# A change to a kernel

A Trainium2 kernel in raw Bass. Each change is traced through the code before it is run; then its result is given, and at the end why.

## The inputs

From the reference program:

~~~python
D_MODEL = 1024
BATCH = 1
SEQ = 256
DEPTH = 1
GRID_W = 64
CTX_LEN = 256
EPS = 1e-6
N_MOD = 6
SGU_WIDTH = 1024
SGU_CHUNK = 128
SGU_GROUPS = 8
SGU_GROUP_DIM = SGU_WIDTH // SGU_GROUPS
GLA_HEADS = 4
GLA_KEY_DIM = D_MODEL // 2
GLA_VAL_DIM = D_MODEL
GLA_HEAD_K = GLA_KEY_DIM // GLA_HEADS
GLA_HEAD_V = GLA_VAL_DIM // GLA_HEADS
GLA_RANK = 16
GLA_GATE_NORMALIZER = 16.0
GLA_CHUNK = 64
D_FF = 2816
CONV_K = 3
IN_SPLITS = (SGU_WIDTH, SGU_WIDTH, GLA_KEY_DIM, GLA_VAL_DIM, D_MODEL, D_MODEL, GLA_KEY_DIM, GLA_VAL_DIM, 2 * GLA_RANK)
D_IN = sum(IN_SPLITS)
OFF_KVG = sum(IN_SPLITS[:6])
DEPTH_2 = 2
N_MIXERS = 2
N_META = 16
GDN_HEADS = 8
GDN_HEAD_DIM = 128
GDN_WIDTH = GDN_HEADS * GDN_HEAD_DIM
GDN_CONV = 4
CHUNK = 64
META_PAD = (-N_META) % CHUNK
SC_WIDTH = D_MODEL
SC_CONV = 3
FFN_CONV = 3
N_LAYERS_A = (DEPTH_2 + 1) // 2
N_LAYERS_B = DEPTH_2 // 2
ALPHA = (2.0 * DEPTH_2) ** 0.25
BETA_INIT = (8.0 * DEPTH_2) ** -0.25
LN_EPS = 1e-5
RMS_EPS = 1e-6
L2_EPS = 1e-6
def setup_inputs(seed=0):
    out = dict(first_inputs(seed))
    for name, value in second_inputs(seed + 1).items():
        if name != "x":
            out[name + "_2"] = value
    return out
def setup_inputs(seed=0):
    import zlib
    import numpy as np
    out = dict(_drawn_inputs(seed))
    spreads = {}
    factors = {'c_ctx': 3.712,
     'b_ada': 4.296,
     'sgu_ln_g': 7.745,
     'sgu_ln_b': 64.0,
     'sgu_b': 3.903,
     'gla_b2': 8.0,
     'gla_norm_g': 4.202,
     'ffn_conv_b': 8.0,
     'a_norm_2': 22.965}
    for name, (base, spread) in spreads.items():
        noise = np.random.default_rng([zlib.crc32(name.encode()), seed]).standard_normal(out[name].shape)
        drawn = base * np.exp(spread * noise) if base else spread * noise
        out[name] = __import__('jax').numpy.asarray(drawn.astype(out[name].dtype))
    for name, factor in factors.items():
        out[name] = (out[name] * factor).astype(out[name].dtype)
    return out
~~~

## The kernel

This version passes the check below. Parts that the changes do not touch are left out, as marked.

~~~python
from contextlib import ExitStack
import numpy as np
import concourse.bass as bass
from concourse import mybir
F32 = mybir.dt.float32
F32R = mybir.dt.float32r
I32 = mybir.dt.int32
ALU = mybir.AluOpType
ACT = mybir.ActivationFunctionType
ds = bass.ds
P = 128
D = 1024
KD = D // P
N1 = 256
META = 16
N2 = META + N1
FF = 2816
KF = FF // P
# ... lines 19 to 23 left out
ALPHA = 4.0 ** 0.25
SLOTS = 4
UB = 8
# ... lines 27 to 56 left out
def bass_two_blocks(nc, a, out):
    ctx = ExitStack()
    with ctx:
        base = nc.sbuf_base + (-nc.sbuf_base) % 64
        where = [base]
        def at(name, shape, offset, dt=F32):
            return nc.alloc_sbuf_tensor_at(name, shape, dt, offset=offset)
# ... lines 64 to 71 left out
        w_hi = sb("w_hi", [P, SLOTS, UB, P], F32R)
        w_lo = sb("w_lo", [P, SLOTS, UB, P], F32R)
# ... lines 74 to 83 left out
        mod = sb("mod", [P, 2, 48])
# ... lines 85 to 105 left out
        arena = where[0]
# ... lines 107 to 120 left out
        adaw = [at(f"adaw{i}", [P, 2, D], o_) for i, o_ in enumerate(
            (area_h, area_s, arena + 69632, arena + 77824, arena + 36864, arena + 53248, arena + 61440))]
        sqx = at("sqx", [P, KD, N2], area_h)
        xr = at("xr", [P, KD, N1], arena + 12288)
        rows = at("rows", [P, 3, D], arena)
        sguw = at("sguw", [P, 8, P], area_c)
        wlr = at("wlr", [P, KD, 96], arena + 28672)
        wlr_hi = at("wlr_hi", [P, KD, 96], arena + 28672 + 3072, F32R)
        wlr_lo = at("wlr_lo", [P, KD, 96], arena + 45056, F32R)
        lrs = at("lrs", [96, 2 * N1], arena + 28672 + 6144, F32R)
        w2 = at("w2", [96, 2, HG * DK], arena + 12288)
        w2s = at("w2s", [96, 2, HG * DK], arena + 12288 + 4096, F32R)
        gu = at("gu", [P, KD, N1], area_s)
        vs = at("vs", [P, 2, D], area_h)
        kd = at("kd", [P, HG, 2 * N1], arena + 69632)
        ks = at("ks", [P, HG, 2 * N1], arena + 77824)
        spare_hi = at("spare_hi", [P, KD, 2 * N1], area_a)[:, :, N1:]
        spare_lo = at("spare_lo", [P, KD, 2 * N1], area_a + 16384)[:, :, N1:]
        qd = [at("qd0", [P, HG, N1], arena + 36864), at("qd1", [P, HG, N1], arena + 28672)]
        qs = [at("qs0", [P, HG, N1], arena + 40960), spare_lo[:, 0:HG]]
        ki = [at("ki0", [P, HG, N1], arena + 45056), at("ki1", [P, HG, N1], arena + 32768)]
        sc_full = [at("sc0", [P, 4, N1], arena + 49152), spare_lo[:, HG:]]
        st0, st1 = [], []
        for d in range(2):
            st0.append(at(f"st0{d}", [P, HG, DV], arena + 53248 + 8192 * d))
            st1.append(at(f"st1{d}", [P, HG, DV], arena + 53248 + 8192 * d + 4096))
        osq = at("osq", [P, HG, 2, N1], area_h)
        orstd = at("orstd", [P, HG, N1], arena + 61440)
        def sc(d, blk, hh):
# ... lines 150 to 157 stand in the diff
        vbuf = at("vbuf", [P, 2, N2], off)
        ucv = at("ucv", [P, KD, N2], arena)
        row_move, row_sq, row_std, row_mean = (at(f"row_{n}", [P, N2], off + 8704 + 1088 * i)
                                               for i, n in enumerate(("move", "sq", "std", "mean")))
        cols = at("cols", [P, 4, 4], off + 8704 + 4352)
        conv_d = at("conv_d", [P, 4], off + 8704 + 4352 + 64)
        u_hi = at("u_hi", [P, KD, N2], arena + 8704, F32R)
        u_lo = at("u_lo", [P, KD, N2], arena + 17408, F32R)
        n_hi = at("n_hi", [P, KD, N1 + 2], arena + 61440, F32R)
        n_lo = at("n_lo", [P, KD, N1 + 2], arena + 69696, F32R)
        N2W = N2 + 2
        a2_hi = at("a2_hi", [P, KD, N2W], area_a, F32R)
        a2_lo = at("a2_lo", [P, KD, N2W], area_a + 8768, F32R)
        kr = at("kr", [P, HN, N2], arena)
        sz = at("sz", [P, HN, N2], arena)
        qr = at("qr", [P, HN, N2], arena + 8704)
        ksq = at("ksq", [P, HN, N2], area_s)
        vr = at("vr", [P, HN, N2], area_s)
        on = at("on", [P, HN, N2], area_s)
        CN0 = CHUNKS[0][1]
        N01 = CN0 + P
        cb = [dict(mt=at("mt0", [P, HN, CN0], area_r), tt=at("tt0", [P, HN, CN0], area_r + 512),
                   uu=at("uu0", [P, HN, CN0], area_r + 1024), dd=at("dd0", [P, HN, CN0], area_r + 1536),
                   yy=at("yy0", [P, HN, CN0 // 2], area_a + 17536 + 8192),
                   kdc=at("kdc0", [P, HN, P], area_x), vb=at("vb0", [P, HN, P], area_x + 4096))]
        for c in (1, 2):
            o_ = arena + 17408 + 12288 * (c - 1)
            B = {n: at(f"{n}{c}", [P, HN, P], o_ + 4096 * i) for i, n in enumerate(("mt", "tt", "uu"))}
            B["yy"] = at(f"yy{c}", [P, HN, P // 2], arena + 41984 + 2048 * (c - 1))
            B["dd"] = at(f"dd{c}", [P, HN, P], arena + 46080 + 4096 * (c - 1))
# ... lines 188 to 214 left out
        wba_hi, wba_lo = (at(f"wba_{n}", [P, KD, 40], where_, F32R) for n, where_ in
                          (("hi", small_at[0]), ("lo", small_at[0] + 1280)))
# ... lines 217 to 219 left out
        banks = [ctx.enter_context(nc.psum_tensor(f"bank{i}", [P, 512], F32)) for i in range(8)]
# ... lines 221 to 223 left out
        hi_ready, lo_ready, unit_used, banks_free = sems("hi_ready lo_ready unit_used banks_free")
# ... lines 225 to 270 left out
        LN_FROM = (Z0, B1, B2, B3)
        S_X, S_GU, S_O, S_MERGED, S_N, S_F, S_H, S_ON, S_LN0, S_LN1, S_U, S_LN2 = range(12)
        whole = (a_hi, a_lo)
        whole2 = (a2_hi[:, :, 0:N2], a2_lo[:, :, 0:N2])
        wide2 = (a2_hi, a2_lo)
        half0 = (a_hi[:, :, 0:N1], a_lo[:, :, 0:N1])
        half1 = (a_hi[:, :, N1:], a_lo[:, :, N1:])
        def pair_bank(k):
            return banks[4 + k % 4][:, (k // 4) * N1:(k // 4 + 1) * N1]
        COLS0 = {"up1": 0, "b_cx": 2 * KF, "b_b": 2 * KF + 16, "up2": 2 * KF + 24}
        def gains_and_shifts(i):
            at_ = PV["ln_mix_g" if i in (LN0, LN0 + 2) else "ln_ffn_g"]
            f0 = 8 * ((i - LN0) // 2)
            return pv[:, at_:at_ + 32].rearrange("p (two m) -> p m two", two=2)[:, f0:f0 + KD]
        def out_of(name):
            return TILE0[name] + TILES_OF[name] + 4
        GROUP0, GROUPS = UNIT0["w_v"] + SLOTS, 4
        reset = banks[6][:, :]
        whole_chunks = [banks[7][:, 0:8 * HG].rearrange("p (h c) -> p h c", h=HG), dec[:, 1]]
        TAPS = [8, 2, 2]
        TAPS0 = [0, 8 * KF, 10 * KF]
        def scaled_before(i):
            return 2 * KF * (i - 1) + 2
        def normed_in(k):
            return banks[6 + k % 2][:, 0:N1]
        def new_x(t):
            return banks[5 + t % 3][:, 0:N1]
        r_f = banks[5][:, N1:2 * N1]
        def first_half(i, pair):
# ... lines 300 to 305 stand in the diff
            end = first + (last - first) // 4 * 4
            with engine.Fori(0, (end - first) // 4) as it:
                for r in range(4):
                    step(it * 4 + (first + r), first + r)
            for pair in range(end, last):
                step(pair, pair)
        STAGES = [("masks", (4, 7)), ("ba", (5, 6)), ("rows", (7,)), ("g1", (4, 5)), ("g2", (6, 7)), ("g0", (4,)), ("hk", (6,)),
                  ("kk1", (4, 5)), ("toks_b", (7,)), ("kk2", (6, 7)), ("fI1", (4, 5)), ("fI2", (6, 7))]
        EXTRA = {1: ([("kk0", (5,))], [], [("fI0", (7,))]),
                 2: ([("y0.1", (7,))], [("ty0.1", (7,))], [("f0.1", (7,))]),
                 3: ([("hq", (5,)), ("y0.2", (7,))], [("ty0.2", (7,))],
                     [("f0.2", (7,)), ("kq1", (4, 5)), ("kq2", (6, 7))]),
                 4: ([("y0.3", (7,)), ("ckq", (5,))], [("ty0.3", (7,))],
                     [("f0.3", (7,)), ("kt1", (4, 5)), ("kt2", (6, 7))]),
                 5: ([("bc1", (5,)), ("bc2", (7,))], [], [("kt0", (5, 7))]),
                 6: ([("vt0", (5, 7))], [("vn0", (5, 7))], [])}
        for lv_, (first_, second_, third_) in EXTRA.items():
            STAGES += [(f"y1.{lv_}", (4,)), (f"y2.{lv_}", (6,)), *first_, *second_, (f"ty1.{lv_}", (4,)),
                       (f"ty2.{lv_}", (6,)), (f"f1.{lv_}", (4, 5)), (f"f2.{lv_}", (6, 7)), *third_]
        STAGES += [("s0", (5, 7)), ("vt1", (4, 6)), ("w1", (5, 7)), ("bc0", (4,)), ("bc3", (6,)), ("vn1", (5, 7)), ("vt2", (4, 6)),
                   ("ov0", (4,)), ("s1", (5, 7)), ("ov1", (4, 6)), ("w2", (5, 7)), ("ho01", (4,)), ("vn2", (5, 7)),
                   ("nbA", (5,)), ("nbB", (7,)), ("ov2", (4, 6)), ("nbC", (1,)), ("ho2", (0,)),
                   ("nb2A", (4,)), ("nb2B", (6,))]
        BANKS = dict(STAGES)
        DONE = {name: i + 1 for i, (name, _) in enumerate(STAGES)}
        TURN = {}
        turns = dict.fromkeys(taken, 0)
        for name_, bs_ in STAGES:
            for b_ in bs_:
                TURN[name_, b_] = turns[b_]
                turns[b_] += 1
        def firsts(ap, lv):
            return ap.rearrange("p h (n two b) -> p h n two b", two=2, b=2 ** lv)[:, :, :, 0]
# ... lines 339 to 346 left out
        def _(sp):
# ... lines 348 to 351 left out
            def stream_unit(name, i, s):
                unit(a[name][ds(i, 1)].rearrange("o p k m -> (o p) k m"), s)
# ... lines 354 to 381 left out
            for name, parts in STREAMS:
                if parts is None:
                    with sp.Fori(0, 2) as it:
                        for j in range(4):
                            for b, (k0, kn) in enumerate(DOWN_SPLIT):
                                n = 3 * j + b
                                sp.wait_ge(lo_ready, it * 12 + (u0 + n - 3))
                                unit_src = a[name][ds(it * 4 + j, 1), :, k0:k0 + kn] \
# ... lines 390 to 404 left out
                    continue
                n = sum(TILES_OF[x_] for x_ in parts)
# ... lines 407 to 459 left out
                for it0, it1, moved in pieces:
                    if it0 < it1:
                        with sp.Fori(it0, it1) as it:
                            for s in range(SLOTS):
                                sp.wait_ge(lo_ready, it * 4 + (u0 + s - 3))
                                stream_unit(name, it * 4 + (s + moved), s)
# ... lines 466 to 471 left out
        def _(pool):
# ... lines 473 to 475 left out
            def remainders(u0, u1):
                with pool.Fori(u0 // 4, u1 // 4) as it:
                    for s in range(SLOTS):
                        pool.wait_ge(hi_ready, it * 4 + (s + 1))
                        pool.tensor_tensor(w_lo[:, s], w_raw[:, s], w_hi[:, s].bitcast(F32), ALU.subtract) \
                            .then_inc(lo_ready, 1)
            remainders(0, GROUP0)
            for g in range(GROUPS):
                with pool.Fori(0, KD) as k:
                    pool.wait_ge(block_hi, k + (8 * g + 1))
                    pool.tensor_tensor(w_lo[:, :, ds(k, 1)], w_raw[:, :, ds(k, 1)], w_hi[:, :, ds(k, 1)].bitcast(F32), ALU.subtract) \
# ... lines 487 to 499 left out
        def _(pe):
            mm = nc.tensor.matmul
            def three(dst, pairs):
                n = 0
                last = 3 * len(pairs) - 1
                for (wh, wl), (xh, xl) in pairs:
                    for w_, x_ in ((wh, xh), (wh, xl), (wl, xh)):
                        ins = mm(dst, w_, x_, start=(n == 0), stop=(n == last))
                        n += 1
                return ins
            def begin(cols, ops, split, tiles, beside=None):
                for k in range(KD):
                    pe.wait_ge(split_hi, 8 * split + k + 1)
                    for s in range(tiles):
                        tk = cols[s]
                        mm(banks[s][:, tk], w_hi[:, s, k], ops[0][:, k, tk], start=(k == 0), stop=False)
                        mm(banks[s][:, tk], w_lo[:, s, k], ops[0][:, k, tk], start=False, stop=False)
                    pe.wait_ge(split_ready, 8 * split + k + 1)
                    for s in range(tiles):
                        tk = cols[s]
                        ins = mm(banks[s][:, tk], w_hi[:, s, k], ops[1][:, k, tk], start=False, stop=(k == KD - 1))
# ... lines 521 to 527 left out
            def lin(name, n, ops, split=None, its=None, tiles=None, beside=None, together=0, first=0):
                u0, t0 = UNIT0[name], TILE0[name]
                if together:
# ... lines 531 to 536 left out
                    if not tiles and its is None:
                        lin(name, n, ops, its=(1, TILES_OF[name] // 4), first=first)
                    return
                def tile(it, s):
                    pe.wait_ge(lo_ready, it * 4 + (u0 + s + 1))
                    pe.wait_ge(banks_free, it * 4 + (t0 + s + 1))
                    m = 0
                    for k in range(KD):
                        if s == 0 and split is not None:
                            pe.wait_ge(split_ready, 8 * split + k + 1)
                        for w_, x_ in ((w_hi, ops[0]), (w_hi, ops[1]), (w_lo, ops[0])):
                            ins = mm(banks[s][:, first:n], w_[:, s, k], x_[:, k, first:n], start=(m == 0), stop=(m == 3 * KD - 1))
# ... lines 549 to 554 left out
                with pe.Fori(*(its or (0, TILES_OF[name] // 4))) as it:
                    for s in range(SLOTS):
                        tile(it, s)
            def up(i, n, ops, split, conv0=0, val0=0, norm=None):
                u0, t0 = UNIT0[f"up{i}"], TILE0[f"up{i}"]
                def tile(bank, s, split=None):
                    m = 0
                    tk = (slice(conv0, n), slice(val0, n))[s % 2]
                    for k in range(KD):
                        if split is not None:
                            pe.wait_ge(split_ready, 8 * split + k + 1)
                        for w_, x_ in ((w_hi, ops[0]), (w_hi, ops[1]), (w_lo, ops[0])):
                            ins = mm(banks[bank][:, tk], w_[:, s, k], x_[:, k, tk], start=(m == 0), stop=(m == 3 * KD - 1))
# ... lines 568 to 580 left out
                if norm is None:
                    for t in range(2):
                        pe.wait_ge(lo_ready, u0 + t + 1)
                        pe.wait_ge(banks_free, t0 + t + 1)
                        for k in range(KD):
# ... lines 586 to 589 left out
                            for m, (w_, x_) in enumerate(((w_hi, n_hi), (w_hi, n_lo), (w_lo, n_hi))):
                                ins = mm(banks[t][:, 0:N1 + 2], w_[:, t, k], x_[:, k], start=(k == 0 and m == 0),
                                         stop=(k == KD - 1 and m == 2))
                        ins.then_inc(unit_used, 1)
                    for k in range(KD):
                        pe.wait_ge(split_hi, 8 * split + k + 1)
                        for t in range(2, 5):
                            if k == 0:
                                pe.wait_ge(lo_ready, u0 + t + 1)
                                if t < 4:
                                    pe.wait_ge(banks_free, t0 + t + 1)
                            mm(banks[t][:, 0:n], w_hi[:, t % SLOTS, k], ops[0][:, k], start=(k == 0), stop=False)
                            mm(banks[t][:, 0:n], w_lo[:, t % SLOTS, k], ops[0][:, k], start=False, stop=False)
                        pe.wait_ge(split_ready, 8 * split + k + 1)
                        for t in range(2, 5):
                            ins = mm(banks[t][:, 0:n], w_hi[:, t % SLOTS, k], ops[1][:, k], start=False, stop=(k == KD - 1))
                            if k == KD - 1:
                                ins.then_inc(unit_used, 1)
                    pe.wait_ge(lo_ready, u0 + 6)
                    tile(5, 1)
                    pair_of_tiles(3, 3, True)
                else:
                    for t in range(8):
                        pe.wait_ge(lo_ready, u0 + t + 1)
                        if t < 6:
                            pe.wait_ge(banks_free, t0 + t - 3)
                        else:
                            pe.wait_ge(std_ready, norm + 1)
                        tile(t, t % SLOTS, split if t == 0 else None)
                        if t == 0:
                            statistics(norm)
                pairs(pe, 4, KF, pair_of_tiles)
# ... lines 622 to 628 stand in the diff
                        for b, (k0, kn) in enumerate(DOWN_SPLIT):
                            s = (3 * j + b) % 4
                            pe.wait_ge(lo_ready, it * 12 + (u0 + 3 * j + b + 1))
# ... lines 632 to 639 stand in the diff
            def claim_tile(i, name, t):
                if t < 4:
                    pe.wait_ge(banks_free, TILE0[name] + t + 1)
                elif t == 7:
                    pe.wait_ge(moved, i - LN0 + 1)
            def down_tiles(j, first, tiles):
                i, name = LN0 + 1, f"down{j}"
                u0 = UNIT0[name]
                for t in tiles:
                    claim_tile(i, name, t)
                    m = 0
                    for b, (k0, kn) in enumerate(DOWN_SPLIT):
                        s = (3 * t + b) % 4
                        pe.wait_ge(lo_ready, u0 + 3 * t + b + 1)
                        for k in range(kn):
                            if t == 0:
                                pe.wait_ge(g_ready, KF * j + k0 + k + 1)
                            for w_, x_ in ((w_hi, g_hi), (w_hi, g_lo), (w_lo, g_hi)):
                                ins = mm(banks[t][:, first:N2], w_[:, s, k], x_[:, k0 + k, first:N2],
                                         start=(m == 0), stop=(m == 3 * KF - 1))
                                m += 1
                        ins.then_inc(unit_used, 1)
            def mixer_tiles(i, name, ops, first, tiles, split=None):
                u0 = UNIT0[name]
                for t in tiles:
                    s = t % SLOTS
                    pe.wait_ge(lo_ready, u0 + t + 1)
                    claim_tile(i, name, t)
                    m = 0
                    for k in range(KD):
                        if t == 0 and split is not None:
                            pe.wait_ge(split_ready, 8 * split + k + 1)
                        for w_, x_ in ((w_hi, ops[0]), (w_hi, ops[1]), (w_lo, ops[0])):
                            ins = mm(banks[t][:, first:N2], w_[:, s, k], x_[:, k, first:N2], start=(m == 0), stop=(m == 3 * KD - 1))
# ... lines 674 to 685 left out
            def b_cx_tiles():
                u0, t0 = UNIT0["b_cx"], TILE0["b_cx"]
                for t in range(16):
# ... lines 689 to 691 left out
                    for k in range(KD):
                        if t == 0:
                            pe.wait_ge(split_ready, 8 * S_LN1 + k + 1)
                        for m, (w_, x_) in enumerate(((w_hi, a2_hi), (w_hi, a2_lo), (w_lo, a2_hi))):
                            ins = mm(banks[s][:, B1:N2W], w_[:, s, k], x_[:, k, B1:N2W], start=(k == 0 and m == 0),
# ... lines 697 to 700 left out
            def b_b_tiles():
                u0, t0 = UNIT0["b_b"], TILE0["b_b"]
                for t in range(8):
# ... lines 704 to 709 left out
                    for k in range(KD):
                        for m, (w_, x_) in enumerate(((w_hi, a2_hi), (w_hi, a2_lo), (w_lo, a2_hi))):
                            ins = mm(banks[s][:, B2:N2W], w_[:, s, k], x_[:, k, B2:N2W], start=(k == 0 and m == 0),
# ... lines 713 to 769 left out
            def tile_blocks(s, k0, k1_):
                for k in range(k0, k1_):
                    if s == 0:
                        pe.wait_ge(split_ready, 8 * S_X + k + 1)
                    for i, (w_, x_) in enumerate(((w_hi, a_hi), (w_hi, a_lo), (w_lo, a_hi))):
                        ins = mm(banks[s][:, :], w_[:, s, k], x_[:, k], start=(k == 0 and i == 0), stop=(k == KD - 1 and i == 2))
# ... lines 776 to 783 left out
            for s, k0, k1_ in ((0, 0, 4), (1, 0, 4), (0, 4, 6), (1, 4, 6), (2, 0, 6), (3, 0, 6)):
                if k0 == 0:
# ... lines 786 to 789 left out
                tile_blocks(s, k0, k1_)
                if s == 1 and k0 == 0:
# ... lines 792 to 798 left out
            for k in range(KD):
                for w_, x_ in ((wlr_hi, a_hi), (wlr_hi, a_lo), (wlr_lo, a_hi)):
                    ins = mm(banks[6][0:96, :], w_[:, k], x_[:, k], start=(m == 0), stop=(m == 3 * KD - 1))
# ... lines 802 to 810 left out
            def by_blocks(name, tiles, g, beside=None):
# ... lines 812 to 815 left out
                for k in range(KD):
                    if u0 >= GROUP0:
                        pe.wait_ge(block_lo, 2 * (u0 - GROUP0) + k + 1)
                    for t, b in enumerate(own):
# ... lines 820 to 822 left out
                        for i, (x_, w_) in enumerate(((a_hi, w_hi), (a_lo, w_hi), (a_hi, w_lo))):
                            ins = mm(banks[b][:, :].rearrange("p (u m) -> p u m", u=SLOTS), x_[:, k, tk], w_[:, :, k],
# ... lines 825 to 1005 left out
            def y(c, lv):
# ... lines 1007 to 1012 left out
                for hh in range(HN):
                    if lv == LOG2P - 1:
                        ins = mm(dst[GC:, hh], B["mt"][0:GC, hh, GC:], B["tt"][0:GC, hh, 0:GC], start=True, stop=True)
                        continue
# ... lines 1017 to 1099 left out
            def ba(k):
                if k == 0:
                    pe.wait_ge(wba_split, 1)
                for m, (w_, x_) in enumerate(((wba_hi, a2_hi), (wba_lo, a2_hi), (wba_hi, a2_lo))):
                    ins = mm(banks[5][0:40, 0:N2], w_[:, k], x_[:, k, 0:N2], start=(k == 0 and m == 0), stop=(k == KD - 1 and m == 2))
# ... lines 1105 to 1270 left out
        def _(act):
            act_n = [0]
            def link(ins):
                act_n[0] += 1
                ins.then_inc(act_seq, 1)
                act.wait_ge(act_seq, act_n[0])
            def fn(out_, in_, f, **kw):
                return nc.scalar.activation(out_, in_, f, **kw)
            def round_unit(u, s):
                act.wait_ge(landed[s], u * 4 + 16 - 4 * s)
                fn(w_hi[:, s], w_raw[:, s], ACT.Copy).then_inc(hi_ready, 1)
            def lin(name, evac, its=None, after=None):
                u0 = UNIT0[name]
                with act.Fori(*(its or (0, TILES_OF[name] // 4))) as it:
                    for s in range(SLOTS):
                        act.wait_ge(unit_used, it * 4 + (u0 + s + 1))
                        if evac is not None:
                            evac(it * 4 + s, s)
                        round_unit(it * 4 + (u0 + s + 4), s)
                        if after is not None:
                            after(it * 4 + s)
            def down(i, after, its=(0, 2)):
                u0 = UNIT0[f"down{i}"]
                with act.Fori(*its) as it:
                    for j in range(4):
                        for b in range(3):
                            n = 3 * j + b
                            act.wait_ge(unit_used, it * 12 + (u0 + n + 1))
                            round_unit(it * 12 + (u0 + n + 4), n % SLOTS)
                        if after is not None:
                            after(it * 4 + j)
# ... lines 1302 to 1319 left out
            def square_after(name):
                def after(t):
                    act.wait_ge(banks_free, t + (TILE0[name] + 5))
                    fn(sq[:, ds(t, 1), 0:N1], x[:, ds(t, 1)], ACT.Square).then_inc(sq_ready, 1)
# ... lines 1324 to 1340 left out
            def modulated(j):
                act.wait_ge(xr_ready, 2 * j + 2)
                for k in (2 * j, 2 * j + 1):
                    act.wait_ge(gain_ready, j + 1)
                    for jj, src in enumerate((xr, ctxt)):
                        ins = fn(a_hi[:, k, jj * N1:(jj + 1) * N1], src[:, k], ACT.Identity, scale=gain[:, jj, k:k + 1],
                                 bias=mod[:, jj, k:k + 1])
# ... lines 1348 to 1370 left out
            lin("w_k", lambda t, s: fn(k1[:, ds(t, 1)], banks[s][:, :].unsqueeze(1), ACT.Copy).then_inc(banks_free, 1))
# ... lines 1372 to 1379 left out
            lin("w_q", lambda t, s: fn(q1[:, ds(t, 1)], banks[s][:, 0:N1].unsqueeze(1), ACT.Copy, scale=DK ** -0.5)
# ... lines 1381 to 1383 left out
            def blocks(g, k0, k1_):
                u0 = GROUP0 + SLOTS * g
                for k in range(k0, k1_):
# ... lines 1387 to 1395 left out
                    fn(w_hi[:, :, k], w_raw[:, :, k], ACT.Copy).then_inc(block_hi, 1)
# ... lines 1397 to 1488 left out
            lin("w_ga", lambda t, s: fn(ga[:, ds(t, 1)], banks[s][:, 0:N1].unsqueeze(1), ACT.Sigmoid).then_inc(banks_free, 1))
# ... lines 1490 to 1496 left out
            lin("w_gb", lambda t, s: fn(gb[:, ds(t, 1)], banks[s][:, 0:N1].unsqueeze(1), ACT.Sigmoid).then_inc(banks_free, 1))
# ... lines 1498 to 1515 left out
            fn(n_hi[:, :, N1:], mod[:, 0, 24:32].unsqueeze(2).broadcast_to([P, KD, 2]), ACT.Copy)
# ... lines 1517 to 1527 left out
            for k in range(KD):
                act.wait_ge(normed, k + 1)
                fn(half1[0][:, k], normed_in(k), ACT.Identity, bias=mod[:, 0, 24 + k:25 + k]).then_inc(split_hi, 1)
# ... lines 1531 to 1535 left out
            def ffn(i, n, f, w_center, bias, first=0):
                u0, j0 = UNIT0[f"up{i}"], KF * i
                nc.scalar.preload_act_table(f)
                def centre(pair, p):
# ... lines 1540 to 1545 left out
                    kw = {"scale": pv[:, ds(pair + w_center, 1)]}
                    if bias is not None:
                        kw["bias"] = pv[:, ds(pair + bias, 1)]
# ... lines 1549 to 1551 left out
                def round_g(pair, p):
                    act.wait_ge(glu_done, pair + (j0 + 1))
                    fn(g_hi[:, ds(pair, 1), first:n], banks[banks_of(p)[1]][:, first:n].unsqueeze(1), ACT.Copy).then_inc(g_rounded, 1)
# ... lines 1555 to 1607 left out
            def prefill(c):
                cn = CHUNKS[c][1]
                fn(cb[c]["uu"][0:cn], ident[0:cn, 0:cn].unsqueeze(1).broadcast_to([cn, HN, cn]), ACT.Copy) \
# ... lines 1611 to 1615 left out
            def product_out(c, n):
                cn = CHUNKS[c][1]
                for i, ((heads, src), b) in enumerate(zip(heads_in(f"kk{c}", cn, cn), BANKS[f"kk{c}"])):
# ... lines 1619 to 1647 left out
            for lv in range(1, LOG2P):
                b = 4 if lv <= 4 else 7
                o_ = (lv - 1) % 4 * P
                view = banks[b][:, o_:o_ + P].rearrange("p (n two b) -> p n two b", two=2, b=2 ** lv)[:, :, 0]
# ... lines 1652 to 1906 left out
            def ffn_normed(i, norm, conv0, val0, w_center):
                u0, j0, q0 = UNIT0[f"up{i}"], KF * i, scaled_before(i)
                def columns(pair, p):
                    act.wait_ge(unit_used, pair * 2 + (u0 + 1))
                    b = banks[banks_of(p)[0]]
                    fn(conv_d[:, p % 4:p % 4 + 1], b[:, N2 + 1:N2W], ACT.Copy, scale=taps_sum[:, i - 1, ds(pair, 1)])
                    fn(cols[:, p % 4, 0:1], b[:, N2:N2 + 1], ACT.Copy).then_inc(cols_ready, 1)
                    round_unit(pair * 2 + (u0 + 4), 2 * (p % 2))
                def centre(pair, p):
# ... lines 1916 to 1918 left out
                    fn(cbuf[:, p % 4, val0:N2], banks[banks_of(p)[0]][:, val0:N2], ACT.Identity,
                       scale=pv[:, ds(pair + w_center, 1)]).then_inc(centre_done, 1)
                def round_g(pair, p):
                    act.wait_ge(glu_done, pair + (j0 + 1))
                    fn(g_hi[:, ds(pair, 1), val0:N2], banks[banks_of(p)[1]][:, val0:N2].unsqueeze(1), ACT.Copy) \
# ... lines 1924 to 1957 left out
            def square_h(name, first):
                def after(t):
                    act.wait_ge(banks_free, t + (TILE0[name] + 5))
                    fn(sq[:, ds(t, 1), first:], h[:, ds(t, 1), first:], ACT.Square).then_inc(sq_ready, 1)
# ... lines 1962 to 2021 left out
        def _(dve):
            v = nc.vector
            dve_n = [0]
            def link(ins):
                dve_n[0] += 1
                ins.then_inc(dve_seq, 1)
                dve.wait_ge(dve_seq, dve_n[0])
            def lanes(ap, k):
                return ap.unsqueeze(1).broadcast_to([ap.shape[0], k, ap.shape[-1]])
            def col(name, i):
                return pv[:, PV[name] + i:PV[name] + i + 1]
            def remainder(i, k, ops, src, shift=None, first=0):
                dve.wait_ge(split_hi, k + (8 * i + 1))
                tile = ds(k, 1)
                hi, lo = ops[0][:, tile, first:].bitcast(F32), ops[1][:, tile, first:]
                if shift is None:
                    ins = v.tensor_tensor(lo, src, hi, ALU.subtract)
                else:
                    ins = v.scalar_tensor_tensor(lo, src, shift, hi, ALU.add, ALU.subtract)
# ... lines 2041 to 2067 left out
            gain_base = mod[:, 0, 8:16]
# ... lines 2069 to 2074 left out
            def twice(ap):
                return ap.unsqueeze(2).broadcast_to([P, 2, 2])
            for j in range(4):
                two = slice(2 * j, 2 * j + 2)
                v.tensor_tensor(ctxt[:, two], ctxt[:, two], lanes(r_ctx, 2), ALU.mult).then_inc(xr_ready, 1)
                v.tensor_tensor(xr[:, two], x[:, two], lanes(r_x, 2), ALU.mult).then_inc(xr_ready, 1)
                dve.wait_ge(mod_flipped, j + 1)
                shift_, scale_ = (banks[2 + j % 2][:, 4 * part:4 * part + 4].rearrange("p (k j) -> p k j", j=2) for part in range(2))
                v.tensor_tensor(mod[:, :, two].rearrange("p j k -> p k j"), shift_, twice(b_ada[:, 0, two]), ALU.add)
                link(v.tensor_tensor(scale_, scale_, twice(norm1_g[:, two]), ALU.mult))
                link(v.tensor_tensor(gain[:, 0:2, two].rearrange("p j k -> p k j"), scale_, twice(gain_base[:, two]), ALU.add))
# ... lines 2086 to 2088 left out
                for k in (2 * j, 2 * j + 1):
                    if k:
                        dve.wait_ge(split_ready, 8 * S_X + k)
                    for jj, src in enumerate((xr, ctxt)):
                        ins = v.tensor_scalar(banks[4][:, jj * N1:(jj + 1) * N1], src[:, k], gain[:, jj, k:k + 1],
                                              mod[:, jj, k:k + 1], ALU.mult, ALU.add)
                    ins.then_inc(full_ready, 1)
                    dve.wait_ge(full_ready, k + 1)
                    remainder(S_X, k, whole, banks[4][:, :].unsqueeze(1))
# ... lines 2098 to 2100 left out
            def modulations(p0, p1):
                for p in range(p0, p1):
                    ring = ADA_RING[p]
                    dve.wait_ge(row_in[ring], 16 * ADA_RING[:p + 1].count(ring))
                    for t in range(2):
                        for b in range(2):
                            part = adaw[ring][:, t, b * 512:(b + 1) * 512]
                            ins = v.scalar_tensor_tensor(part, part, 1.0, banks[4 + b][:, :], ALU.mult, ALU.mult,
                                                         accum_out=mod[:, b, 16 + 2 * p + t:17 + 2 * p + t])
# ... lines 2110 to 2149 left out
            def per_chunk(ap, n):
                return ap.rearrange("p h c -> p (h c)").unsqueeze(2).broadcast_to([P, HG * n, GC])
# ... lines 2152 to 2160 left out
            def chunk_factors(d):
# ... lines 2162 to 2171 left out
                v.tensor_tensor(by_chunk(qs[d]), by_chunk(qd[d]), qmul[:, d].unsqueeze(3).broadcast_to([P, HG, 4, GC]), ALU.mult)
# ... lines 2173 to 2215 left out
            link(v.tensor_tensor(mod[:, 0, 16:48], mod[:, 0, 16:48], mod[:, 1, 16:48], ALU.add))
            link(v.tensor_tensor(mod[:, 0, 16:48], mod[:, 0, 16:48], pv[:, PV["b_ada"] + 16:PV["b_ada"] + 48], ALU.add))
            v.scalar_tensor_tensor(gain[:, 2], mod[:, 0, 32:40], 1.0, pv[:, PV["norm2_g"]:PV["norm2_g"] + KD], ALU.add, ALU.mult)
# ... lines 2219 to 2237 left out
            for b in range(4):
                dve.wait_ge(sgu_done, b + 1)
                bias = rows[:, 2].rearrange("p (k t) -> p k t", k=8)[:, b::4].unsqueeze(2).broadcast_to([P, 2, 2, P])
# ... lines 2241 to 2244 left out
                v.tensor_tensor(gu[:, b::4], bank_pair(b), gu[:, b::4], ALU.mult).then_inc(gated, 2)
            dve.wait_ge(banks_free, out_of("w_r"))
            for b in range(4):
                dve.wait_ge(osq_ready, b + 1)
                v.tensor_tensor(bank_pair(b), bank_pair(b), sr[:, b::4], ALU.mult).then_inc(o_gated, 1)
            for k in range(KD):
                remainder(S_GU, k, half1, gu[:, k:k + 1])
            for b in range(2):
                hs = slice(2 * b, 2 * b + 2)
                dve.wait_ge(ostd_ready, b + 1)
                ins = v.reciprocal(orstd[:, hs], orstd[:, hs])
            link(ins)
            for b in range(4):
                dve.wait_ge(o_gated, b + 1)
                v.tensor_tensor(bank_pair(b), bank_pair(b), orstd[:, b // 2::2].unsqueeze(2).broadcast_to([P, 2, 1, N1])
                                .rearrange("p h v t -> p (h v) t"), ALU.mult).then_inc(ob_ready, 1)
            def begin_sum():
                v.memset(part_sum[:], 0.0).then_inc(part_seq, 1)
            def add_to_sum(q, t, s, src):
                if s < 3:
                    dve.wait_ge(part_seq, t + (9 * q + 1))
                    part = part_sum[:, 0:src.shape[-1]].unsqueeze(1)
                    v.tensor_tensor(part, part, src, ALU.add).then_inc(part_seq, 2 if s == 2 else 1)
            def lin(name, take):
                u0 = UNIT0[name]
                with dve.Fori(0, TILES_OF[name] // 4) as it:
                    for s in range(SLOTS):
                        dve.wait_ge(unit_used, it * 4 + (u0 + s + 1))
# ... lines 2273 to 2282 stand in the diff
                                       ALU.mult, ALU.subtract).then_inc(split_ready, 1)
            dve.wait_ge(split_ready, 8 * S_O + 8)
            u0 = UNIT0["w_br_a"]
            for t in range(KD):
                dve.wait_ge(unit_used, u0 + t + 1)
                v.tensor_tensor(pair_bank(t), banks[t % SLOTS][:, 0:N1], ga[:, t], ALU.mult).then_inc(banks_free, 1)
            u0, t0 = UNIT0["w_br_b"], TILE0["w_br_b"]
            for t in range(KD + 1):
                if t < KD:
                    dve.wait_ge(unit_used, u0 + t + 1)
                    v.tensor_tensor(gb[:, t], banks[t % SLOTS][:, 0:N1], gb[:, t], ALU.mult).then_inc(banks_free, 1)
                if t:
                    dve.wait_ge(split_hi, 8 * S_MERGED + t)
                    v.tensor_tensor(half1[1][:, t - 1], pair_bank(t - 1), half1[0][:, t - 1].bitcast(F32), ALU.subtract) \
                        .then_inc(split_ready, 1)
                if t < KD:
                    dve.wait_ge(banks_free, t0 + t + 5)
# ... lines 2300 to 2307 stand in the diff
                begin_sum()
                return take
            def scaled_rest(t):
                dve.wait_ge(split_hi, 8 * S_N + t + 1)
                v.scalar_tensor_tensor(n_lo[:, t, 0:N1], new_x(t), gain[:, 2, t:t + 1], n_hi[:, t, 0:N1].bitcast(F32),
                                       ALU.mult, ALU.subtract).then_inc(split_ready, 1)
            u0 = UNIT0["w_o"]
            grown = banks[4][:, 0:N1]
            dve.wait_ge(split_ready, 8 * S_MERGED + KD)
            v.memset(grown, 0.0).then_inc(part_seq, 1)
            for t in range(KD):
                dve.wait_ge(unit_used, u0 + t + 1)
                if t > 2:
                    dve.wait_ge(split_ready, 8 * S_N + t - 2)
                v.scalar_tensor_tensor(new_x(t), banks[t % SLOTS][:, 0:N1], mod[:, 0, t + 16:t + 17], x[:, t],
                                       ALU.mult, ALU.add).then_inc(banks_free, 1)
                if t == 1:
                    dve.wait_ge(split_hi, 8 * S_N + 1)
                    v.tensor_tensor(n_lo[:, :, N1:], mod[:, 0, 24:32].unsqueeze(2).broadcast_to([P, KD, 2]),
                                    n_hi[:, :, N1:].bitcast(F32), ALU.subtract)
                if t:
                    scaled_rest(t - 1)
                if t % 4 < 3:
                    dve.wait_ge(sq_ready, 8 * RMS_F + t + 1)
                    dve.wait_ge(part_seq, t + 1)
                    v.tensor_tensor(part_sum[:, 0:N1] if t == KD - 2 else grown, grown, sq[:, t, 0:N1], ALU.add) \
                        .then_inc(part_seq, 2 if t % 4 == 2 else 1)
            scaled_rest(KD - 1)
            dve.wait_ge(split_ready, 8 * S_N + KD)
            dve.wait_ge(std_ready, RMS_F + 1)
            link(v.reciprocal(r_f, rstd[:, 0:N1]))
            for k in range(KD + 1):
# ... lines 2340 to 2346 left out
                if k:
                    dve.wait_ge(split_hi, 8 * S_F + k)
                    v.scalar_tensor_tensor(half1[1][:, k - 1], normed_in(k - 1), mod[:, 0, 23 + k:24 + k],
# ... lines 2350 to 2364 left out
            def ffn(i, n, taps, first=0):
                j0, half = KF * i, len(taps) // 2
                def tap(m, pair, p):
                    w, to, frm = taps[m]
                    dst = to(cbuf[:, p % 4, 0:n])
                    v.scalar_tensor_tensor(dst, frm(banks[banks_of(p)[0]][:, 0:n]), pv[:, ds(pair + w, 1)], dst,
# ... lines 2371 to 2375 left out
                def rest(pair, p):
                    dve.wait_ge(g_rounded, pair + (j0 + 1))
                    jj = ds(pair, 1)
                    v.tensor_tensor(g_lo[:, jj, first:n], banks[banks_of(p)[1]][:, first:n].unsqueeze(1),
                                    g_hi[:, jj, first:n].bitcast(F32), ALU.subtract).then_inc(g_ready, 1)
# ... lines 2381 to 2447 left out
            def per_tokens(c, j, heads, n_):
                cn = CHUNKS[c][1]
                return toks[0:cn, c, j, heads].unsqueeze(2).broadcast_to([cn, heads.stop - heads.start, n_])
# ... lines 2451 to 2463 left out
            def key_products(c, exp, filled):
# ... lines 2465 to 2467 left out
                for heads, src, _ in staged(f"kk{c}", cn, cn):
# ... lines 2469 to 2503 left out
            def masked(c, lv):
# ... lines 2505 to 2509 left out
                mask = halves[0:cn, lv - 1, 0:cn // 2].unsqueeze(1).broadcast_to([cn, HN, cn // 2])
# ... lines 2511 to 2520 left out
            def queries(i):
                dve.wait_ge(stage_done, DONE[f"bc{i}"])
                b = BANKS[f"bc{i}"][0]
                two = qr[:, 2 * i:2 * i + 2, CN0:N2]
                v.tensor_tensor(two, two, banks[b][:, :].rearrange("p (h t) -> p h t", h=2), ALU.mult).then_inc(taken[b], 1)
# ... lines 2526 to 2544 left out
            v.tensor_tensor(tok[:, 3, CN0:].rearrange("p (c t) -> p c t", c=2),
                            glast[:, 1:3].unsqueeze(2).broadcast_to([HN, 2, P]),
# ... lines 2547 to 2718 left out
            dve.sem_inc(on_copied, 2)
            factor(1, "ho2", t2)
            for i, (name, heads) in enumerate((("nbA", slice(0, 3)), ("nbB", slice(3, 6)))):
                dve.wait_ge(og01_hi, i + 1)
                rest(early(name, heads), heads, t01).then_inc(taken[BANKS[name][0]], 1)
            both = early("nbC", slice(6, 8))
            scaled(both, slice(6, 8), t01)
            gate_z(both[:, 0:1], slice(6, 7), t01, og01_ready)
            a4 = late("nb2A", slice(0, 4))
            scaled(a4, slice(0, 4), t2)
            gate_z(a4, slice(0, 4), t2, og2_ready)
            dve.wait_ge(og01_hi, 3)
            rest(both[:, 0:1], slice(6, 7), t01)
            b4 = late("nb2B", slice(4, 8))
            scaled(b4, slice(4, 8), t2)
            gate_z(b4[:, 0:3], slice(4, 7), t2, og2_ready)
            dve.wait_ge(split_hi, 8 * S_ON + 4)
            rest(a4, slice(0, 4), t2).then_inc(split_ready, 4)
            dve.wait_ge(split_hi, 8 * S_ON + 7)
            rest(b4[:, 0:3], slice(4, 7), t2).then_inc(split_ready, 3)
            gate_z(both[:, 1:2], slice(7, 8), t01, og01_ready)
            gate_z(b4[:, 3:4], slice(7, 8), t2, og2_ready)
            dve.wait_ge(og01_hi, 4)
            rest(both[:, 1:2], slice(7, 8), t01).then_inc(taken[1], 1)
            dve.wait_ge(split_hi, 8 * S_ON + 8)
            rest(b4[:, 3:4], slice(7, 8), t2).then_inc(split_ready, 1)
            def add_to_h(i, name, units):
                j, u0, t0 = i - LN0, UNIT0[name], TILE0[name]
                tk = slice(LN_FROM[j], N2)
# ... lines 2748 to 2755 stand in the diff
                dve.wait_ge(banks_free, t0 + 1 + 5)
                link(v.tensor_copy(h_sum, h[:, 0, tk]))
                v.tensor_tensor(part_sum[:, tk], h_sum, h[:, 1, tk], ALU.add).then_inc(part_seq, 1)
                add(2)
                add(3)
                dve.wait_ge(banks_free, t0 + 3 + 5)
                dve.wait_ge(mean_ready, 1)
                for k in range(KD):
                    v.scalar_tensor_tensor(h[:, k, tk], q, -4.0 if k < 4 else -4.0 / ALPHA, h[:, k, tk], ALU.mult, ALU.add) \
                        .then_inc(cent_ready, 1)
                dve.wait_ge(cent_ready, 8)
                def add_tile(t):
                    link(v.tensor_tensor(h_sum, h_sum, h[:, t, tk], ALU.add))
                def add_square(t):
                    dve.wait_ge(sq_ready, 8 * i + t + 1)
                    link(v.tensor_tensor(sq_sum, sq_sum, sq[:, t, tk], ALU.add))
                link(v.tensor_copy(h_sum, h[:, 0, tk]))
                dve.wait_ge(sq_ready, 8 * i + 1)
                link(v.tensor_copy(sq_sum, sq[:, 0, tk]))
                for t in range(1, 4):
                    add_tile(t)
                    add_square(t)
                for t in range(4, 8):
                    add(t)
                    if t > 4:
                        if t < 7:
                            add_square(t - 1)
                        else:
# ... lines 2784 to 2818 left out
            def before_norm(i, name, units, split, late):
# ... lines 2820 to 2825 left out
                def add(t):
                    dve.wait_ge(unit_used, u0 + units * (t + 1))
                    return v.scalar_tensor_tensor(bank(t), h[:, t, tk], ALPHA, bank(t), ALU.mult, ALU.add)
                def moved_h(t):
                    ins = v.scalar_tensor_tensor(h[:, t, tk], move, -4.0 / ALPHA, h[:, t, tk], ALU.mult, ALU.add)
# ... lines 2831 to 2917 left out
            def ffn_normed(i, norm, taps, conv0, val0):
# ... lines 2919 to 2935 left out
                def tap(m, pair, p):
                    w, to, frm = taps[m]
                    dst = to(cbuf[:, p % 4, 0:N2])
                    v.scalar_tensor_tensor(dst, frm(banks[banks_of(p)[0]][:, 0:N2]), pv[:, ds(pair + w, 1)], dst,
# ... lines 2940 to 2951 left out
                def rest(pair, p):
                    dve.wait_ge(g_rounded, pair + (j0 + 1))
                    jj = ds(pair, 1)
                    v.tensor_tensor(g_lo[:, jj, val0:N2], val_of(p).unsqueeze(1), g_hi[:, jj, val0:N2].bitcast(F32),
# ... lines 2956 to 3133 left out
~~~

## The check

Each version is built for the chip and then run in the instruction-level simulator with its race detector on. The run must end, and the outputs must be finite and agree with the reference within bounds. A version can fail by a data race, a semaphore race, a deadlock, NaN or inf, wrong values, a read of memory that it has not written, or a refusal by the build. The simulator fills memory that was never written with NaN and refuses most reads of bytes that still belong to an earlier tile.

## Change 1, to the kernel above

~~~diff
--- before.py
+++ after.py
@@ -150,8 +150,8 @@
             return sc_full[d][:, 2 * blk + hh // 2, (hh % 2) * P:(hh % 2 + 1) * P]
         def kt(blk, hh):
             return spare_hi[:, 2 * blk + hh // 2, (hh % 2) * DK:(hh % 2 + 1) * DK]
-        g_hi = at("g_hi", [P, KF, N2], arena, F32R)
-        g_lo = at("g_lo", [P, KF, N2], arena + 23936, F32R)
+        g_parts = at("g_parts", [P, 2, KF, N2], arena, F32R)
+        g_hi, g_lo = g_parts[:, 0], g_parts[:, 1]
         off = arena + 47872
         cbuf = at("cbuf", [P, 4, N2], off)
         gbuf = at("gbuf", [P, 2, N2], off + 6528)
@@ -300,6 +300,8 @@
             return (2 * pair + 1) * (TAPS[i] // 2) + TAPS0[i]
         def convolved(i, pair):
             return (pair + 1) * TAPS[i] + (TAPS0[i] + TAPS[i] // 2 - 1)
+        def product_halves(t):
+            return t < KD - 1
         def banks_of(pair):
             return 2 * (pair % 4), 2 * (pair % 4) + 1
         def pairs(engine, first, last, step):
@@ -622,7 +624,7 @@
             def down(i, n, its=(0, 2), first=0):
                 name = f"down{i}"
                 u0, t0 = UNIT0[name], TILE0[name]
-                with pe.Fori(*its) as it:
+                for it in range(*its):
                     for j in range(4):
                         pe.wait_ge(banks_free, it * 4 + (t0 + j + 1))
                         m = 0
@@ -632,8 +634,18 @@
                             for k in range(kn):
                                 if j == 0:
                                     pe.wait_ge(g_ready, KF * i + k0 + k + 1)
+                                kk = k0 + k
+                                if product_halves(4 * it + j):
+                                    lo = lambda: mm(banks[j][:, 0:N1], w_lo[:, s, k], g_hi[:, kk, first:n], start=False, stop=False)
+                                    if kk == KF - 1:
+                                        lo()
+                                    ins = mm(banks[j][:, :].rearrange("p (two n) -> p two n", two=2), w_hi[:, s, k],
+                                             g_parts[:, :, kk, first:n], start=(kk == 0), stop=(kk == KF - 1))
+                                    if kk < KF - 1:
+                                        ins = lo()
+                                    continue
                                 for w_, x_ in ((w_hi, g_hi), (w_hi, g_lo), (w_lo, g_hi)):
-                                    ins = mm(banks[j][:, first:n], w_[:, s, k], x_[:, k0 + k, first:n],
+                                    ins = mm(banks[j][:, 0:N1], w_[:, s, k], x_[:, kk, first:n],
                                              start=(m == 0), stop=(m == 3 * KF - 1))
                                     m += 1
                             ins.then_inc(unit_used, 1)
@@ -2273,10 +2285,9 @@
                         take(it * 4 + s, s)
             def down(name, take):
                 u0 = UNIT0[name]
-                with dve.Fori(0, 2) as it:
-                    for j in range(4):
-                        dve.wait_ge(unit_used, it * 12 + (u0 + 3 * j + 3))
-                        take(it * 4 + j, j)
+                for t in range(KD):
+                    dve.wait_ge(unit_used, u0 + 3 * t + 3)
+                    take(t, t % SLOTS)
             for k in range(KD):
                 dve.wait_ge(split_hi, 8 * S_O + k + 1)
                 v.scalar_tensor_tensor(half0[1][:, k], pair_bank(k), col("gla_norm_g", k), half0[0][:, k].bitcast(F32),
@@ -2300,8 +2311,12 @@
                     v.tensor_tensor(pair_bank(t), gb[:, t], pair_bank(t), ALU.add).then_inc(merged, 1)
             def residual(i, name, j):
                 def take(t, s):
-                    v.scalar_tensor_tensor(x[:, ds(t, 1)], banks[s][:, 0:N1].unsqueeze(1), mod[:, 0, ds(t + j * KD, 1)],
-                                           x[:, ds(t, 1)], ALU.mult, ALU.add).then_inc(banks_free, 1)
+                    tile = banks[s]
+                    if product_halves(t):
+                        link(v.scalar_tensor_tensor(x[:, t], tile[:, N1:], mod[:, 0, t + j * KD:t + j * KD + 1], x[:, t],
+                                                    ALU.mult, ALU.add))
+                    v.scalar_tensor_tensor(x[:, t], tile[:, 0:N1], mod[:, 0, t + j * KD:t + j * KD + 1], x[:, t],
+                                           ALU.mult, ALU.add).then_inc(banks_free, 1)
                     if s < 3:
                         dve.wait_ge(sq_ready, t + (8 * i + 1))
                         add_to_sum(i - RMS_F, t, s, sq[:, ds(t, 1), 0:N1])
@@ -2748,8 +2763,11 @@
                 q, h_sum, sq_sum = (banks[b][:, tk] for b in (4, 6, 7))
                 def add(t):
                     dve.wait_ge(unit_used, u0 + units * (t + 1))
-                    v.scalar_tensor_tensor(h[:, t, tk], h[:, t, tk], ALPHA, banks[t % SLOTS][:, tk], ALU.mult, ALU.add) \
-                        .then_inc(banks_free, 1)
+                    ins = v.scalar_tensor_tensor(h[:, t, tk], h[:, t, tk], ALPHA, banks[t % SLOTS][:, 0:N1], ALU.mult, ALU.add)
+                    if product_halves(t):
+                        link(ins)
+                        ins = v.tensor_tensor(h[:, t, tk], h[:, t, tk], banks[t % SLOTS][:, N1:], ALU.add)
+                    ins.then_inc(banks_free, 1)
                 dve.wait_ge(shifted, 8 * j)
                 add(0)
                 add(1)
~~~

### Trace

1. The hunks.
- Hunk 1: `g_hi`, `g_lo` become the two halves of one float32r tensor `g_parts` [P, 2, KF, N2] at `arena`.
- Hunk 2: adds `product_halves(t)`, true for t < 7.
- Hunk 3: PE `down` is unrolled. For tiles 0 to 6, `w_hi` runs against both g halves into the whole bank viewed [P, 2, 256], and `w_lo` against `g_hi` into columns 0:256. Tile 7 writes `banks[j][:, 0:N1]` instead of `first:n`. Touches banks 0 to 3, `banks_free`, `lo_ready`, `g_ready`, `unit_used`.
- Hunk 4: DVE `down` is unrolled over t = 0..7, waiting on `unit_used`.
- Hunk 5: `take` in `residual` adds the upper bank half to `x` for t < 7, through `link` (`dve_seq`).
- Hunk 6: `add` in `add_to_h` reads columns 0:256, and for t < 7 also 256:512, instead of `tk`.

2. Layout. KF·N2·4 = 22·272·4 = 23936 bytes, the old offset of `g_lo`. The total 47872 equals `off = arena + 47872`. No byte moves. Writers `round_g` and `rest` use the views, so all reads stay under the name `g_parts`.

3. Shapes in PE `down`. The destination holds 2·256 = 512 fp32, one bank, which is the limit in the Trainium skill, "PSUM — Partial Sum Buffer". The moving operand `g_parts[:, :, kk, first:n]` needs n − first = 256: n = 256 with first = 0, or n = 272 with first = 16. Its outer step is 22·272 = 5984 elements, below 32768. The calls of `down` are left out.

4. Accumulation for a tile t < 7. At kk = 0 the wide matmul has `start=True`, clears the bank's bits and writes all 512 columns; `lo()` then adds onto 0:256. At kk = 10 both add. At kk = 21 `lo()` comes first and the wide matmul with `stop=True` ends the group. Lower half: hi·hi + lo·hi; upper half: hi·lo. Their sum is the old three-term product. Tile 7 keeps the old loop with m = 0..65 and its own `start`.

5. `unit_used` counts. `ins.then_inc(unit_used, 1)` follows each of three units. `ins` is `lo()` for kk < 21 and the wide matmul at kk = 21, in each case the last one issued. Matmuls complete in program order according to the same page, so the slot and the bank are finished when the count rises. DVE waits u0+3t+3: u0+3 at t = 0, u0+15 at t = 4 (old: 12 + u0 + 3), u0+24 at t = 7. The values are unchanged.

6. `link` inside `take`. It uses the Python counter `dve_n`, which is right only outside a hardware loop. DVE `down` is now a Python loop, so each link waits on its own value. Could `residual` also be handed to `lin`, a `Fori`? The w_o residual is written out by hand at `u0 = UNIT0["w_o"]`, and `i - RMS_F` with `part_seq` value t + 9q + 1 continues after its nine increments (1 + 1+1+2 + 1+1+2). That fits one use, for the first down. The call itself is left out.

7. Ordering on `x`. The second `scalar_tensor_tensor` reads `x[:, t]` written by the first; `link` closes it. It has one PSUM tensor input, an SBUF tensor and an SBUF pointer scalar, all legal for VectorE. `banks_free` rises on the second instruction, after the first has completed, so PE reuse of both halves at tile t+4 is ordered. ScalarE's `square_after` waits `banks_free` ≥ TILE0+t+5 and sees the final `x`. g·upper + x, then g·lower + that, gives the same value.

8. Are the upper halves of banks 0 to 3 free during `down`? The up tiles use columns up to N2W of those banks, through `banks_of`. Tiles with j = 0 wait `g_ready` for every k up to KF, and `rest` reads the value bank last. The first write at kk = 0 clears bits and writes bank 0 under the same `banks_free` and `g_ready` waits as before; the old write already covered 0:256 or 16:272 of the same bank, and guards hold by bank. No persistent data is printed in banks 0 to 3: `r_f` is in bank 5, `pair_bank` in 4 to 7. Nothing printed is overwritten.

9. Who calls `add_to_h`? `add` now assumes the producer is PE `down`. If `mixer_tiles` or `down_tiles` fed it, data would sit in `first:N2` with no halves, giving wrong sums or unwritten columns. `LN_FROM = (Z0, B1, B2, B3)` has four norms. `mixer_tiles` and `down_tiles` write `banks[t]` for t up to 7 and match `before_norm`, which uses `bank(t)` and `moved`; `down_tiles` is fixed at i = LN0+1. `ffn_normed` for up1 and up2 and the wide `b_cx` consume three norms through that path. `add_to_h` uses `banks[t % SLOTS]` and plain counts `mean_ready, 1` and `cent_ready, 8`, which hold for a single call only. That leaves the last norm, after down2, fed by `down` with `its` split, which is the function changed.

10. Width of `tk` there. It is `slice(B3, N2)`. The final output drops the 16 meta tokens, which fits B3 = 16 and width 256, matching `[:, 0:N1]` and `[:, N1:]`. The value of B3 is left out. `val0` of the last FFN must cover 16:272 of both g halves, as the old read `first:n` required too.

11. Ordering in `add`. For t = 0: wait `unit_used` u0+3, ALPHA·h + lower, link, then h + upper, with `banks_free` on the last. `tensor_tensor` has one SBUF and one PSUM input, allowed. `dve.wait_ge(banks_free, t0 + 1 + 5)` still marks the end of tile 1, and `t0 + 3 + 5` the end of tile 3, before `h` is read again. For t = 7 a single instruction reads 0:256, where PE tile 7 now writes. One increment per tile remains. For t = 4..6 the first write to `h` follows `cent_ready` 8; the later reads of `h[:, t]` by `add_tile` are left out.

12. Legality of a float32r matmul with a 3-D moving operand and 3-D PSUM output. `by_blocks` builds a rearranged bank output, and each half here is 256 contiguous, even-length columns, 512 in total. On further float32r pattern limits the Trainium skill does not say.

13. Weighing. Semaphore counts, accumulation order and layout close on printed lines. Residual risk lies in the unseen calls: a width other than 256 would be refused at build. The riskiest new access is the read-modify-write of `h[:, t, tk]` with `banks[t % SLOTS][:, N1:]`, closed by `link(ins)` and by moving `then_inc(banks_free, 1)` onto the last instruction. The version is expected to pass.

Verdict before the run: it passes the check (chance of passing: 80 in 100).

### Result

The version passed the check. It also gave the right result on a Trainium2 chip.

## Why change 1 passed

A near version read memory that it had not written, or went out of bounds:

~~~text
RuntimeError: Attempt to read data for sbuf tensor g_parts_127 (id: 84) accessed memory that's potentially conflicting with
  - g_hi_125 (line 63, 
~~~

From that version to this one:

~~~diff
--- before.py
+++ after.py
@@ -151,8 +151,7 @@
         def kt(blk, hh):
             return spare_hi[:, 2 * blk + hh // 2, (hh % 2) * DK:(hh % 2 + 1) * DK]
-        g_hi = at("g_hi", [P, KF, N2], arena, F32R)
-        g_lo = at("g_lo", [P, KF, N2], arena + 23936, F32R)
+        g_parts = at("g_parts", [P, 2, KF, N2], arena, F32R)
+        g_hi, g_lo = g_parts[:, 0], g_parts[:, 1]
         off = arena + 47872
-        g_parts = at("g_parts", [P, 2, KF, N2], arena, F32R)
         cbuf = at("cbuf", [P, 4, N2], off)
         gbuf = at("gbuf", [P, 2, N2], off + 6528)
~~~

The easiest place to break was the new operand of the wide matmul in PE `down`, `g_parts[:, :, kk, first:n]`. It reads both g halves under a name that did not exist before, while `round_g` and `rest` write `g_hi` and `g_lo`. The line `g_hi, g_lo = g_parts[:, 0], g_parts[:, 1]` makes those two names views of `g_parts`, so each byte the matmul reads was written under the tensor it reads.

The near version kept `g_hi` and `g_lo` as tensors of their own at `arena` and `arena + 23936` and laid `g_parts` over the same bytes. No printed line wrote `g_parts`; the bytes of its first half belonged to `g_hi`. The message names that pair: a read of `g_parts_127` "potentially conflicting with" `g_hi_125`. The reader is likely the wide matmul, the only printed read of `g_parts`.

The deciding rule is the check's and shows in the message: the simulator refuses most reads of bytes that still belong to another tile, a matmul's operand among them, even when the addresses agree. They do agree: 22·272·4 = 23936 bytes per half, 47872 in all, equal to `off`. The near version on a chip: not run.

The other new accesses, the two-step updates of `x` and `h`, are ordered by `link`, with `banks_free` raised by the last instruction. The chip run gave the right result.

The trace in hindsight. Step 2 decided it: "all reads stay under the name `g_parts`", with 23936 and 47872 recounting correctly.

Several steps rested on left-out lines: step 3 (the calls of `down`, n − first = 256), step 6 (the single use of `residual`), step 9 (the caller of `add_to_h`, found by elimination), step 10 (`B3`, `val0`), and step 11 (the later `add_tile` reads). Step 8 rested partly on the old write sharing the bank.

The pass settles the widths and the callers. The build and the chip run settle step 12's doubt: the 3-D float32r matmul into a full bank of 512 columns is accepted and gives right values.

To carry over. When a change adds one tensor over the bytes of two existing ones so that a single instruction can read both, check that the old names become views of the new tensor, so that the writers and the new reader use the same tensor. Matching offsets alone do not satisfy the simulator's ownership check.
